# A change to a kernel

A Trainium2 kernel in raw Bass. Each change is traced through the code before it is run; then its result is given, and at the end why.

## The inputs

From the reference program:

~~~python
D_MODEL = 1024
BATCH = 1
SEQ = 1024
DEPTH = 1
DEC_BATCH = 8
DEC_SEQ = 16
PAST_LEN = 512
CHUNK = 64
SB_HEADS = 8
SB_HEAD_DIM = 64
SB_WIDTH = SB_HEADS * SB_HEAD_DIM
SB_Q_BLOCK = 128
HG_HEADS = 4
HG_KEY_DIM = 128
HG_VAL_DIM = 128
HG_KEY_WIDTH = HG_HEADS * HG_KEY_DIM
HG_VAL_WIDTH = HG_HEADS * HG_VAL_DIM
HG_BLOCK = 16
NORM_EPS = 1e-6
IN_SIZES = (SB_WIDTH, SB_WIDTH, SB_WIDTH, SB_WIDTH,
            HG_KEY_WIDTH, HG_KEY_WIDTH, HG_VAL_WIDTH, HG_VAL_WIDTH,
            D_MODEL, D_MODEL)
IN_WIDTH = sum(IN_SIZES)
kernel_name = 'stickbreak_hgrn2_streaming_step'
_drawn_inputs = setup_inputs
def setup_inputs(seed: int = 0) -> dict:
    key = jax.random.key(seed)
    ks = jax.random.split(key, 16)
    f32 = jnp.float32
    nrm = lambda k, shape: jax.random.normal(k, shape, f32)
    return {
        'x_prompt': nrm(ks[0], (BATCH, SEQ, D_MODEL)),
        'x_sample': nrm(ks[1], (DEC_BATCH, DEC_SEQ, D_MODEL)),
        'cache_sb_k': nrm(ks[2], (DEPTH, DEC_BATCH, PAST_LEN, SB_HEADS, SB_HEAD_DIM)),
        'cache_sb_v': nrm(ks[3], (DEPTH, DEC_BATCH, PAST_LEN, SB_HEADS, SB_HEAD_DIM)),
        'state_hgrn': 0.5 * nrm(ks[4], (DEPTH, DEC_BATCH, HG_HEADS, HG_KEY_DIM, HG_VAL_DIM)),
        'g_pre': 1.0 + 0.02 * nrm(ks[5], (DEPTH, D_MODEL)),
        'w_in': nrm(ks[6], (DEPTH, D_MODEL, IN_WIDTH)) * D_MODEL ** -0.5,
        'b_gate': 0.02 * nrm(ks[7], (DEPTH, 2 * D_MODEL)),
        'hg_lb_raw': 0.1 * nrm(ks[8], (DEPTH + 1, HG_KEY_WIDTH)),
        'hg_norm_g': 1.0 + 0.02 * nrm(ks[9], (DEPTH, HG_HEADS, HG_VAL_DIM)),
        'w_branch_a': nrm(ks[10], (DEPTH, SB_WIDTH, D_MODEL)) * SB_WIDTH ** -0.5,
        'w_branch_b': nrm(ks[11], (DEPTH, HG_VAL_WIDTH, D_MODEL)) * HG_VAL_WIDTH ** -0.5,
        'w_out': nrm(ks[12], (DEPTH, D_MODEL, D_MODEL)) * D_MODEL ** -0.5,
        'g_post': 1.0 + 0.02 * nrm(ks[13], (DEPTH, D_MODEL)),
    }
def setup_inputs(seed=0):
    import zlib
    import numpy as np
    out = dict(_drawn_inputs(seed))
    spreads = {}
    factors = {}
    for name, (base, spread) in spreads.items():
        noise = np.random.default_rng([zlib.crc32(name.encode()), seed]).standard_normal(out[name].shape)
        drawn = base * np.exp(spread * noise) if base else spread * noise
        out[name] = jnp.asarray(drawn.astype(out[name].dtype))
    for name, factor in factors.items():
        out[name] = (out[name] * factor).astype(out[name].dtype)
    return out
~~~

## The kernel

This version passes the check below. Parts that the changes do not touch are left out, as marked.

~~~python
from contextlib import ExitStack
import numpy as np
import concourse.bass as bass
from concourse import mybir
F32 = mybir.dt.float32
F32R = mybir.dt.float32r
ALU = mybir.AluOpType
ACT = mybir.ActivationFunctionType
P = 128
D = 1024
SEQ, STREAMS, DSEQ, PAST = 1024, 8, 16, 512
TOK = SEQ + STREAMS * DSEQ
WIN = 384
NW = TOK // WIN
KT_N = D // P
PAIRS = 4
DH = 64
QW = 512
NS = 24
PIECES = 3
EPS = 1e-6
BIG = 3.0e38
BLK = 32
NBLK = SEQ // BLK
NT = TOK // P
# ... lines 26 to 34 left out
def attention_steps():
    return [(wd, j, h) for wd in range(SEQ // QW) for j in range(4 * wd + 3, -1, -1) for h in range(2)]
STEPS = attention_steps()
assert len(STEPS) == NS
def diagonal(n):
    wd, j, _ = STEPS[n]
    return j >= 4 * wd
def first_col(n):
    wd, j, _ = STEPS[n]
    return P * max(j - 4 * wd, 0)
def diagonals_until(n):
    return sum(diagonal(i) for i in range(n + 1))
DIAGS = diagonals_until(NS - 1)
def sums_until(n):
    return sum(STEPS[i][1] > 0 for i in range(n + 1))
SUMS = sums_until(NS - 1)
def spread(weights, total):
    out, acc, done = [], 0.0, 0
    for w in weights:
        acc += w
        upto = int(round(total * acc / sum(weights)))
        out.append(list(range(done, upto)))
        done = upto
    return out
B_STEPS = NS + 3
B_PIECES = spread([700 if n < 2 else max(QW - first_col(n), 300) if n < NS else 400 for n in range(B_STEPS)], 12 * PIECES)
A_STEPS = 3 + NT + 3
A_PIECES = spread([5, 4, 4] + [2] * (A_STEPS - 3), 12 * PIECES)
def ended(pieces):
    return [x // PIECES for x in pieces if x % PIECES == PIECES - 1]
MERGE = [("gate", dm, kind) for dm in range(3) for kind in range(2)] + [("branch", dm, 0) for dm in range(3)]
for _dm in range(3, 8):
    MERGE += [("gate", _dm, 0), ("gate", _dm, 1), ("branch", _dm, 0)]
def gate_window_no(dm, kind, w):
    return 3 * GATE_G0 + 6 * dm + 3 * kind + w
def win_of(g):
    if g < GATE_G0:
        return 3 * g
    if g >= OUT_G0:
        return OUT_W0 + 3 * (g - OUT_G0)
    what, dm, kind = MERGE[g - GATE_G0]
    assert what == "gate"
    return gate_window_no(dm, kind, 0)
GATE_B_SLOT = (8, 7, 6, 8, 7, 8, 7, 8)
def slot_user_before(dm, kind):
    slot = dm if kind == 0 else GATE_B_SLOT[dm]
    return max([d for d in range(dm) if GATE_B_SLOT[d] == slot], default=-1)
ROW_OF = (4, 5, 6, 3, 0, 1, 2, 7)
def prologue_window(i):
    return (i % 2, i // 2) if i < 6 else (i // 3, i % 3)
def output_product(n):
    return divmod(n, 3) if n < 18 else (6 + n % 2, (n - 18) // 2)
def tile_rank(n):
    wd, j, _ = STEPS[n]
    return 4 * wd + 3 - j
def rows_until(n):
    return sum(tile_rank(i) > 0 for i in range(n + 1))
def sum_rows_until(n):
    return sum(tile_rank(i) > 1 for i in range(n + 1))
SPLITS, SUM_SPLITS = rows_until(NS - 1), sum_rows_until(NS - 1)
GROUPS = ((0, 4), (4, 8), (8, 9))
OUT_STEP = (5, 9, 10)
MS_STEP = (6, 10, 11)
STACK_STEPS = (9, 10, 11)
RELOAD_STEPS = (7, 9, 11)
def build(nc, xT, wch, ckT, cv, st, c1, c2, yT, okT, ov, osp, oss, spill):
    with ExitStack() as ctx:
        off = [0]
        base = nc.sbuf_base + (-nc.sbuf_base) % 32
        ctx.enter_context(nc.sbuf_tensor("arena", [P, (nc.sbuf_usable_end - base) // 4 - 16], F32))
        limit = (nc.sbuf_usable_end - base) - 64
        def at(name, shape, dt, offset):
            size = 4 * int(np.prod(shape[1:]))
            assert offset + size <= limit, (name, offset + size, limit)
            return nc.alloc_sbuf_tensor_at(name, shape, dt, offset=base + offset)
        def take(name, shape, dt=F32):
            o = off[0]
            off[0] += 4 * int(np.prod(shape[1:]))
            off[0] += (-off[0]) % 32
            return at(name, shape, dt, o), o
        def over(offset):
            o = [offset]
            def place(name, shape, dt=F32):
                t = at(name, shape, dt, o[0])
                o[0] += 4 * int(np.prod(shape[1:]))
                return t
            return place
        def sem(name):
            return ctx.enter_context(nc.semaphore(name))
        xh, _ = take("xh", [P, KT_N, TOK], F32R)
        xl, _ = take("xl", [P, KT_N, TOK], F32R)
        wr, wl, wh = [], [], []
        for i in range(3):
            t, o = take(f"wr{i}", [P, KT_N, P])
            wr.append(t)
            wl.append(at(f"wl{i}", [P, KT_N, P], F32R, o))
        for i in range(2):
            wh.append(take(f"wh{i}", [P, KT_N, P], F32R)[0])
        k1, _ = take("k1", [P, C1_W])
        lbv, _ = take("lbv", [P, 5, 4])
        ngate, _ = take("ngate", [P, 16])
        slot_order = (0, 1, 7, 8, 2, 3, 4, 5, 6)
        stage, slots = [], {}
        for name, m in zip(("qT", "kT", "zA", "v_nat", "hq", "kb", "lf", "i_nat", "zB"), slot_order):
            t, o = take(name, [P, TOK])
            stage.append(t)
            slots[m] = at(f"slot{m}", [P, TOK], F32, o)
            if m == 0:
                slots_base = o
        qT, kT, zA, v_nat, hq, kb, lf, i_nat, zB = stage
        qlo = at("qlo", [P, TOK], F32R, slots_base)
        xres = at("xres", [P, KT_N, TOK], F32, slots_base)
        work = off[0]
        KT_, kt_o = take("KTc", [P, STREAMS, PAST])
        V_, v_o = take("Vc", [P, STREAMS, 4, P])
        KS = [at(f"KS{h}", [P, SEQ], F32R, v_o + 4 * SEQ * h) for h in range(2)]
        QS = [at(f"QS{h}", [P, SEQ], F32R, v_o + 4 * SEQ * (2 + h)) for h in range(2)]
        k2, _ = take("k2", [P, C2_W])
        qbd, _ = take("qbd", [P, STREAMS, 2, DSEQ])
        kTs, _ = take("kTs", [P, P])
        vs, _ = take("vs", [P, P])
        zAs, _ = take("zAs", [P, P])
        tmpT = [take(f"tmpT{i}", [P, WIN])[0] for i in range(2)]
        negtri_r, _ = take("negtri_r", [P, P], F32R)
        negones_r, _ = take("negones_r", [P, P], F32R)
        bm, _ = take("bm", [P, NBLK + STREAMS])
        be, _ = take("be", [P, NBLK + STREAMS])
        gg, _ = take("gg", [P, NBLK + STREAMS])
        em, _ = take("em", [P, STREAMS])
        bt_o = off[0]
        E = [take(f"E{i}", [P, QW])[0] for i in range(3)]
        SPH = [take(f"SPH{i}", [P, QW], F32R)[0] for i in range(2)]
        SPL = [take(f"SPL{i}", [P, QW], F32R)[0] for i in range(2)]
        SUM = [take(f"SUM{h}", [P, QW])[0] for h in range(2)]
        SUH = [take(f"SUH{h}", [P, QW], F32R)[0] for h in range(2)]
        SUL = [take(f"SUL{h}", [P, QW], F32R)[0] for h in range(2)]
        aw_o = off[0]
        Aw = [take(f"Aw{i}", [P, QW])[0] for i in range(2)]
        hrs_s, _ = take("hrs_s", [P, P])
        place = over(bt_o)
# ... lines 175 to 177 left out
        EK = place("EK", [P, TOK])
        EQ = place("EQ", [P, TOK])
# ... lines 180 to 200 left out
        OC, HSQ, HRS = (oc, oc, oc_s), (hsq, hsq, hsq_s), (hrs, hrs, hrs_s)
# ... lines 202 to 217 left out
        bank = [ctx.enter_context(nc.psum_tensor(f"bank{i}", [P, 512], F32)) for i in range(8)]
        CH, Z, OB, TB, XB = bank[0:2], bank[2:5], bank[5], bank[6], bank[7]
        UA, UB = (bank[2], bank[4]), (bank[3], bank[5])
        def cst(d, t, name):
            o, n = d[name]
            return t[:, o:o + n]
# ... lines 224 to 241 left out
        s_ev = sem("window_out_of_psum")
# ... lines 243 to 254 left out
        s_qkl = sem("keys_queries_low")
# ... lines 256 to 274 left out
        s_kout = sem("k_stored")
# ... lines 276 to 348 left out
        def need(eng, s, v):
            if v > 0:
                eng.wait_ge(s, v)
        def chunk_done(eng, g):
            if g < 0:
                return
            if g == 0:
                eng.wait_ge(s_win, 5)
            elif GATE_G0 <= g < OUT_G0 and MERGE[g - GATE_G0][0] == "branch":
                eng.wait_ge(s_u, 3 * MERGE[g - GATE_G0][1] + 3)
            else:
                eng.wait_ge(s_win, win_of(g) + 3)
        def attention_over(eng, p):
            need(eng, s_a, NS * (p + 1))
            need(eng, s_S, SUMS * (p + 1))
        def recurrence_over(eng, p, norm=True):
            need(eng, s_ss, 2 * (p + 1))
            if norm:
                need(eng, s_hg, 3 * (p + 1))
            need(eng, s_gs, 2 * (p + 1))
            need(eng, s_ch, NBLK * (p + 1))
            need(eng, s_hki, p + 1)
            need(eng, s_hqd, p + 1)
        block = ctx.enter_context(nc.Block())
        @block.sync
        def _(sp):
            def load_chunk(g):
                chunk_done(sp, g - 3)
                sp.dma_start(wr[g % 3][:, :, :], wch[g].rearrange("p (k c) -> p k c", c=P)).then_inc(s_raw[g % 3], 16)
            def load_x(w, half):
                r = slice(4 * half, 4 * half + 4)
                sp.dma_start(xw[w][:, r, :], xT[:, r, w * WIN:(w + 1) * WIN]).then_inc(s_x[w][half], 16)
            def store_kv(pp):
                sp.wait_ge(s_ev, win_of(1 + (8 * pp if pp else 0)) + 3)
                sp.dma_start(okT[pp], kT[:, :]).then_inc(s_kout, 16)
                sp.wait_ge(s_te, 6 * pp + 3)
                sp.dma_start(ov[pp].rearrange("(t s) c -> s t c", s=P), v_nat[:, :].rearrange("s (t c) -> s t c", c=P)).then_inc(s_vout, 16)
            load_x(0, 0)
            load_x(0, 1)
            sp.dma_start(k1[:, :], c1).then_inc(s_c, 16)
            sp.dma_start(k2[:, :], c2).then_inc(s_c, 16)
            load_chunk(0)
            load_x(1, 0)
            load_x(1, 1)
            load_chunk(1)
            load_x(2, 0)
            load_x(2, 1)
            for g in range(2, 7):
                load_chunk(g)
            store_kv(0)
            for p in range(PAIRS):
                recurrence_over(sp, p - 1)
                if p:
                    sp.wait_ge(s_sso, 16 * p)
                    sp.wait_ge(s_so, 16 * p)
                    sp.wait_ge(s_os, p)
                else:
                    sp.wait_ge(s_xlo, NW * 4)
                    sp.wait_ge(s_xsa, NW * 3)
                sp.dma_start(KT_[:, :, :], ckT[p].rearrange("i d s -> d i s")).then_inc(s_kv[0], 16)
                for g in range(4 + 8 * p + 3, 8 + 8 * p + 2):
                    load_chunk(g)
                sp.wait_ge(s_qk, NS * (p + 1))
                sp.dma_start(V_[:, :, :, :].rearrange("s i j c -> s i (j c)"), cv[p].rearrange("i s n -> s i n")).then_inc(s_kv[1], 16)
                load_chunk(8 + 8 * p + 2)
                sp.wait_ge(s_gA, 2 * (p + 1))
                sp.dma_start(spill[p, :, 0:SEQ], zA[:, 0:SEQ]).then_inc(s_spA, 16)
                sp.wait_ge(s_zs, 3 * (p + 1))
                recurrence_over(sp, p - 1)
                sp.dma_start(S0s[:, :, :], st[p].rearrange("i c v -> c i v")).then_inc(s_S0l, 16)
                sp.wait_ge(s_gs, 2 * (p + 1))
                sp.dma_start(spill[p, :, SEQ:TOK], zAs[:, :]).then_inc(s_spA, 16)
                if p == PAIRS - 1:
                    sp.wait_ge(s_os, PAIRS)
                    sp.wait_ge(s_hki, PAIRS)
                    sp.wait_ge(s_hqd, PAIRS)
                    sp.wait_ge(s_spA, 32 * (PAIRS - 1))
                    for t in range(3):
                        sp.dma_start(graw[:, ROW_OF[t], :], spill[t]).then_inc(s_gr[t], 16)
                for g in range(8 + 8 * p + 3, 12 + 8 * p + 3):
                    load_chunk(g)
                sp.wait_ge(s_ch, NBLK * (p + 1))
                sp.dma_start(osp[p], St[NBLK % 8][:, :]).then_inc(s_so, 16)
                sp.wait_ge(s_hg, 3 * (p + 1))
                sp.dma_start(spill[PAIRS + p], zB[:, :]).then_inc(s_spB, 16)
                sp.wait_ge(s_ss, 2 * (p + 1))
                sp.dma_start(oss[p].rearrange("i c v -> c i v"), S0s[:, :, :]).then_inc(s_sso, 16)
                if p + 1 < PAIRS:
                    store_kv(p + 1)
            recurrence_over(sp, PAIRS - 1)
            sp.wait_ge(s_h3, NT * PAIRS)
            sp.wait_ge(s_hm, 3 * PAIRS)
            sp.wait_ge(s_spA, 32 * PAIRS)
            sp.wait_ge(s_spB, 16 * PAIRS)
            for t in range(3, 8):
                sp.dma_start(graw[:, ROW_OF[t], :], spill[t]).then_inc(s_gr[t], 16)
            for g in range(39, 64):
                load_chunk(g)
            sp.wait_ge(s_ml, 10)
            sp.dma_start(xres[:, :, :], xT).then_inc(s_xr, 16)
            for w in range(NW):
                for lo, hi in ((0, 3), (3, 6), (6, 8)):
                    if lo < 6:
                        sp.wait_ge(s_yo, 2 * w + lo // 3 + 1)
                    else:
                        sp.wait_ge(s_yo3, w + 1)
                    r = slice(lo, hi)
                    sp.dma_start(yT[:, r, w * WIN:(w + 1) * WIN], yb[:, r, w * WIN:(w + 1) * WIN]).then_inc(s_out, 16)
            sp.wait_ge(s_out, 16 * 3 * NW)
            sp.wait_ge(s_kout, 16 * PAIRS)
            sp.wait_ge(s_vout, 16 * PAIRS)
            sp.wait_ge(s_so, 16 * PAIRS)
            sp.wait_ge(s_sso, 16 * PAIRS)
        @block.tensor
        def _(pe):
            def product(g, w, q, n=None):
                n = win_of(g) + w if n is None else n
                if q == 0:
                    if w == 0:
                        pe.wait_ge(s_whi, g + 1)
                        pe.wait_ge(s_wlo, g + 1)
                    need(pe, s_ev, n - 1)
                for m in range(8 * q, 8 * q + 8):
                    k, part = m // 3, m % 3
# ... lines 473 to 483 left out
                    if m == 23:
                        i.then_inc(s_win, 1)
            def transpose_window(n, idx, src):
                pe.wait_ge(s_ev, n + 1)
                need(pe, s_te, idx)
                for t in range(3):
                    i = nc.tensor.transpose(TB[:, t * P:(t + 1) * P], src[:, t * P:(t + 1) * P], ident)
                i.then_inc(s_tr, 1)
            def turn_attention(pp, w12):
                c, w = divmod(w12, 3)
                if c == 2:
                    transpose_window(win_of(8 * pp if pp else 0) + w12, 6 * pp + w, tmpT[(12 * pp + w) % 2])
            def turn_recurrence(p, w12):
                c, w = divmod(w12, 3)
                if c == 2:
                    transpose_window(win_of(4 + 8 * p) + w12, 6 * p + 3 + w, tmpT[(12 * p + 6 + w) % 2])
            def x_square_sum(w):
                pe.wait_ge(s_xsa, 3 * (w + 1))
                for r in range(2):
                    i = nc.tensor.matmul(Z[w][:, 0:WIN], negones, xsa[w % 2][:, r, :], start=(r == 0), stop=(r == 1))
                i.then_inc(s_xms, 1)
            pe.wait_ge(s_c, 32)
            x_square_sum(0)
            for i12 in range(12):
                c, w = prologue_window(i12)
                for q in range(PIECES):
                    if (i12, q) in ((0, 2), (2, 1)):
                        x_square_sum(1 + i12 // 2)
                    product(c, w, q, i12)
                if i12:
                    turn_attention(0, i12 - 1)
            turn_attention(0, 11)
            for p in range(PAIRS):
                need(pe, s_ch, NBLK * p)
                need(pe, s_atm, NT * p)
                need(pe, s_ss, 2 * p)
                late = []
                for n in range(B_STEPS):
                    if n < NS:
                        wd, j, h = STEPS[n]
                        c0, t = first_col(n), NS * p + n
                        if n == 0:
                            pe.wait_ge(s_qkh, 6 * (p + 1))
                            pe.wait_ge(s_qkl, 4 * (p + 1))
                        need(pe, s_a, t - 2)
                        c0 = min(c0, QW // 2)
                        keys, queries = slice(j * P, (j + 1) * P), slice(wd * QW + c0, (wd + 1) * QW)
                        head = slice(DH * h, DH * h + DH)
                        nc.tensor.matmul(Z[n % 3][:, c0:QW], KS[h][:, keys], QS[h][:, queries], start=True, stop=False)
                        nc.tensor.matmul(Z[n % 3][:, c0:QW], KS[h][head, keys], qlo[head, queries],
                                         start=False, stop=True).then_inc(s_qk, 1)
                    mid = len(B_PIECES[n]) // 2
                    for x in B_PIECES[n][:mid]:
                        product(4 + 8 * p + x // 9, x // 3 % 3, x % 3)
                    if 2 <= n <= NS + 1:
                        m = n - 2
                        wd, j, h = STEPS[m]
                        c0, t, q = first_col(m), NS * p + m, tile_rank(m)
                        def add(weights, rows, lo):
                            return nc.tensor.matmul(Z[m % 3][:, lo:QW], weights, rows[:, lo:QW], start=False, stop=True,
                                                    skip_group_check=True)
                        if q == 0:
                            pe.wait_ge(s_cr, 2)
                            pe.wait_ge(s_sp, t + 1)
                            i = add(negtri, E[m % 3], c0)
                        else:
                            pe.wait_ge(s_sph, SPLITS * p + rows_until(m))
                            add(negtri_r[:, :], SPH[m % 2], c0)
                            cs = first_col(m - 2)
                            if q == 1:
                                pe.wait_ge(s_S, SUMS * p + sums_until(m - 2))
                                add(negones, SUM[h], cs)
                            else:
                                pe.wait_ge(s_Sh, SUM_SPLITS * p + sum_rows_until(m))
# ... lines 558 to 560 left out
                            pe.wait_ge(s_spl, SPLITS * p + rows_until(m))
                            i = add(negtri_r[:, :], SPL[m % 2], c0)
                        i.then_inc(s_cum, 1)
                    for x in B_PIECES[n][mid:]:
                        product(4 + 8 * p + x // 9, x // 3 % 3, x % 3)
                    if n >= 3:
                        m = n - 3
                        wd, j, h = STEPS[m]
                        c0, t = first_col(m), NS * p + m
                        if m == 0:
                            need(pe, s_oc, 3 * p)
# ... lines 572 to 586 left out
                for m in range(A_STEPS):
                    if m == 0:
# ... lines 589 to 591 left out
                        qall = qbd[:, :, :, :].rearrange("p i h t -> p (i h t)")
                        nc.tensor.matmul(Z[2][:, 0:256], kTs[:, :], qall, start=True, stop=True).then_inc(s_zs, 1)
                        for half in (1, 0):
                            for j2 in range(2):
# ... lines 596 to 630 left out
                    if m >= 3:
# ... lines 632 to 637 left out
                        if c < NT:
# ... lines 639 to 641 left out
                            if c >= 7:
                                pe.wait_ge(s_hl, 3 * p + 1)
                            nc.tensor.transpose(XB[:, 0:P], lf[:, c * P:(c + 1) * P], ident).then_inc(s_kt, 1)
                            pe.wait_ge(s_hqd, p + 1)
                            pe.wait_ge(s_hki, p + 1)
# ... lines 647 to 701 left out
                        if c in MS_STEP:
# ... lines 703 to 707 left out
                            if g:
                                pe.wait_ge(s_hl, 3 * p + g)
                            nc.tensor.matmul(XB[:, 0:n], negones, HSQ[g][:, 0:n], start=True, stop=True).then_inc(s_hm, 1)
                    else:
                        for x in A_PIECES[m]:
# ... lines 713 to 746 left out
            def y_square_sum(w, last):
                if last:
                    pe.wait_ge(s_yq, 20 + 2 * w)
                    nc.tensor.matmul(Z[w][:, 0:WIN], no4[:, :], ysq[w][:, :], start=False, stop=True).then_inc(s_yn, 1)
                else:
                    pe.wait_ge(s_ya, 3 * (KT_N - 3) + w + 1)
                    nc.tensor.matmul(Z[w][:, 0:WIN], no4[:, :], ysa[w][:, :], start=True, stop=False)
# ... lines 754 to 767 left out
        def _(act):
            def evacuate(n, dst, waits):
                for s, v in waits:
                    need(act, s, v)
                act.wait_ge(s_win, n + 1)
                nc.scalar.activation(dst, CH[n % 2][:, 0:WIN], ACT.Copy).then_inc(s_ev, 1)
            def tmp_free(idx):
                pair, r = divmod(idx - 2, 12)
                if idx < 2:
                    return
                half, r = divmod(r, 6)
                act.wait_ge(s_silu if r >= 3 else s_tr, 6 * pair + 3 * half + r % 3 + 1)
            def silu(n, idx, half, dst, waits):
                t = tmpT[idx % 2][:, :]
                tmp_free(idx)
                act.wait_ge(s_win, n + 1)
                nc.scalar.activation(t, CH[n % 2][:, 0:WIN], ACT.Exp, scale=-1.0).then_inc(s_ex, 1)
                evacuate(n, dst, waits)
                act.wait_ge(s_ex, half + 1)
                nc.scalar.activation(t, t, ACT.Ln, bias=1.0).then_inc(s_sg1, 1)
                act.wait_ge(s_sg1, half + 1)
                nc.scalar.activation(t, t, ACT.Exp, scale=-1.0).then_inc(s_sg, 1)
            def window_attention(pp, w12):
                c, w = prologue_window(w12) if pp == 0 else divmod(w12, 3)
                n = win_of(8 * pp if pp else 0) + w12
                cols = slice(w * WIN, (w + 1) * WIN)
                copies = (s_cp, 5 * pp)
                if c == 0:
                    for s, v in ((s_qk, NS * pp), copies):
                        need(act, s, v)
                    act.wait_ge(s_win, n + 1)
                    nc.scalar.activation(qT[:, cols], CH[n % 2][:, 0:WIN], ACT.Copy, scale=DH ** -0.5).then_inc(s_ev, 1)
                elif c == 1:
                    evacuate(n, kT[:, cols], ((s_qk, NS * pp), copies, (s_kout, 16 * pp)))
                elif c == 2:
                    tmp_free(12 * pp + w)
                    evacuate(n, tmpT[(12 * pp + w) % 2][:, :], ())
                else:
                    silu(n, 12 * pp + 3 + w, 6 * pp + w, zA[:, cols], (copies, (s_spA, 32 * pp)))
            def high_parts(pp, what):
                if what == 0:
                    act.wait_ge(s_ev, win_of(8 * pp if pp else 0) + 6)
                    if pp:
                        act.wait_ge(s_os, pp)
                    else:
                        act.wait_ge(s_xlo, 4 * NW)
                        act.wait_ge(s_xsa, 3 * NW)
                for h in range(2):
                    own, other = slice(DH * h, DH * h + DH), slice(DH * (1 - h), DH * (1 - h) + DH)
                    dst, src = ((KS[h][own, :], kT), (QS[h][own, :], qT), (QS[h][other, :], qT))[what]
                    nc.scalar.activation(dst, src[own, 0:SEQ], ACT.Copy).then_inc(s_qkh, 1)
            def window_recurrence(p, w12):
                c, w = divmod(w12, 3)
                n = win_of(4 + 8 * p) + w12
                cols = slice(w * WIN, (w + 1) * WIN)
                if c == 0:
                    evacuate(n, hq[:, cols], ((s_h3, NT * p),))
                elif c == 1:
                    need(act, s_at, NT * p)
                    need(act, s_hke, 2 * p)
                    act.wait_ge(s_win, n + 1)
                    nc.scalar.activation(kb[:, cols], CH[n % 2][:, 0:WIN], ACT.Exp).then_inc(s_ev, 1)
                elif c == 2:
                    tmp_free(12 * p + 6 + w)
                    evacuate(n, tmpT[(12 * p + 6 + w) % 2][:, :], ())
                else:
                    silu(n, 12 * p + 9 + w, 6 * p + 3 + w, zB[:, cols], ((s_spB, 16 * p),))
            def forget(p, w):
                k = kb[:, w * WIN:(w + 1) * WIN]
                act.wait_ge(s_ev, win_of(5 + 8 * p) + w + 1)
                nc.scalar.activation(k, k, ACT.Ln, bias=1.0).then_inc(s_f1, 1)
                act.wait_ge(s_f1, 3 * p + w + 1)
                nc.scalar.activation(k, k, ACT.Exp, scale=-1.0, bias=lbv[:, 4, p:p + 1]).then_inc(s_f, 1)
                act.wait_ge(s_f, 3 * p + w + 1)
                need(act, s_kt, NT * p)
                nc.scalar.activation(lf[:, w * WIN:(w + 1) * WIN], k, ACT.Ln, scale=-1.0, bias=1.0).then_inc(s_lf, 1)
            def window_gate(dm, kind, w):
                n = gate_window_no(dm, kind, w)
                s = slots[dm if kind == 0 else GATE_B_SLOT[dm]][:, w * WIN:(w + 1) * WIN]
                if w == 0:
                    gate_slot_free(dm, kind)
                act.wait_ge(s_win, n + 1)
                nc.scalar.activation(s, CH[n % 2][:, 0:WIN], ACT.Exp, scale=-1.0,
                                     bias=ngate[:, 8 * kind + dm:8 * kind + dm + 1]).then_inc(s_ev, 1)
                act.wait_ge(s_ev, n + 1)
                nc.scalar.activation(s, s, ACT.Ln, bias=1.0).then_inc(s_g1, 1)
                act.wait_ge(s_g1, 6 * dm + 3 * kind + w + 1)
                nc.scalar.activation(s, s, ACT.Exp, scale=-1.0).then_inc(s_sig, 1)
            def gate_slot_free(dm, kind):
                if dm < 2:
                    act.wait_ge(s_qk, NS * PAIRS)
                    act.wait_ge(s_av, NS * PAIRS)
                    act.wait_ge(s_cp, 5 * PAIRS)
                    act.wait_ge(s_kout, 16 * PAIRS)
                    act.wait_ge(s_vout, 16 * PAIRS)
                    act.wait_ge(s_spA, 16 * (2 * PAIRS - 1))
                if dm == 2:
                    act.wait_ge(s_h3, NT * PAIRS)
                    act.wait_ge(s_spB, 16 * PAIRS)
                need(act, s_mg, 3 * (slot_user_before(dm, kind) + 1))
            def gated_high(t):
                act.wait_ge(s_gr[t], 16)
                nc.scalar.activation(gh[:, ROW_OF[t], :], graw[:, ROW_OF[t], :], ACT.Copy).then_inc(s_gh, 1)
            nc.scalar.preload_act_table_set("natural_log_exp_and_others")
            def square_x(w, r):
                act.wait_ge(s_x[w][r // 2], 16)
                if r == 0:
                    need(act, s_xms, w - 1)
                else:
                    need(act, s_xsa, 3 * w + r - 2)
                dst = xsa[w % 2] if r == 0 else xsq[(3 * w + r) % 2]
                nc.scalar.activation(dst[:, :, :], xw[w][:, 2 * r:2 * r + 2, :], ACT.Square).then_inc(s_xsq, 1)
            for r in range(4):
                square_x(0, r)
# ... lines 882 to 912 left out
            for p in range(PAIRS):
                recurrence_over(act, p - 1, norm=False)
                late = []
                for n in range(B_STEPS):
                    if n < NS:
# ... lines 918 to 920 left out
                        need(act, s_S, SUMS * p + (sums_until(n - 3) if n >= 3 else 0))
                        nc.scalar.activation(E[n % 3][:, c0:QW], Z[n % 3][:, c0:QW], ACT.Exp).then_inc(s_E, 1)
                        act.wait_ge(s_E, t + 1)
                        nc.scalar.activation(E[n % 3][:, c0:QW], E[n % 3][:, c0:QW], ACT.Ln, bias=1.0).then_inc(s_L, 1)
                    if 2 <= n <= NS + 1:
                        m = n - 2
# ... lines 927 to 929 left out
                        if m < 2:
                            need(act, s_hg, 3 * p)
                        nc.scalar.activation(Aw[m % 2][:, c0:QW], Z[m % 3][:, c0:QW], ACT.Exp).then_inc(s_a, 1)
                    for c, w in late:
                        if c == 1:
# ... lines 935 to 1014 left out
            def y_rstd(w):
                act.wait_ge(s_yn, w + 1)
                nc.scalar.activation(yrs[w][:, :], Z[w][:, 0:WIN], ACT.Ln, scale=-1.0 / D, bias=eps_col).then_inc(s_yl, 1)
                act.wait_ge(s_yl, w + 1)
                nc.scalar.activation(yrs[w][:, :], yrs[w][:, :], ACT.Exp, scale=-0.5).then_inc(s_yr, 1)
            act.wait_ge(s_u, 24)
            for n in range(3 * KT_N):
                k, w = output_product(n)
                act.wait_ge(s_win, OUT_W0 + n + 1)
                need(act, s_ya, 3 * (k - 2) + w + 1 if k > 1 else 0)
                dst = ysa[w] if k == 0 else ysq[w]
                nc.scalar.activation(dst[:, :], CH[n % 2][:, 0:WIN], ACT.Square).then_inc(s_yq, 1)
                nc.scalar.activation(yb[:, k, w * WIN:(w + 1) * WIN], CH[n % 2][:, 0:WIN], ACT.Copy,
                                     scale=gpost[:, k:k + 1]).then_inc(s_ev, 1)
                if n in (20, 22):
                    y_rstd(n // 2 - 10)
            y_rstd(2)
        @block.vector
        def _(dve):
            V = nc.vector
            def split_weights(g):
                dve.wait_ge(s_raw[g % 3], 16 * (g // 3 + 1))
                chunk_done(dve, g - 2)
                V.tensor_copy(wh[g % 2][:, :, :], wr[g % 3][:, :, :]).then_inc(s_whi, 1)
                dve.wait_ge(s_whi, g + 1)
                V.tensor_tensor(wl[g % 3][:, :, :], wr[g % 3][:, :, :], wh[g % 2][:, :, :].bitcast(F32),
                                ALU.subtract).then_inc(s_wlo, 1)
            def turned(idx, dst, waits):
                for s, v in waits:
                    need(dve, s, v)
                dve.wait_ge(s_tr, idx + 1)
                V.tensor_copy(dst, TB[:, 0:WIN]).then_inc(s_te, 1)
            def window_attention(pp, w12):
                c, w = divmod(w12, 3)
                if w == 0:
                    split_weights(8 * pp + c + 1)
            def low_parts(pp, what):
                dve.wait_ge(s_qkh, 6 * pp + (2, 6)[what])
                for h in range(2):
                    own, other = slice(DH * h, DH * h + DH), slice(DH * (1 - h), DH * (1 - h) + DH)
                    dst, src, high = ((KS[h][other, :], kT, KS[h]), (qlo[own, 0:SEQ], qT, QS[h]))[what]
                    V.tensor_tensor(dst, src[own, 0:SEQ], high[own, :].bitcast(F32), ALU.subtract).then_inc(s_qkl, 1)
            def turn_attention(pp, w12):
                c, w = divmod(w12, 3)
                if c == 2:
                    turned(6 * pp + w, v_nat[:, w * WIN:(w + 1) * WIN], ((s_av, NS * pp), (s_vout, 16 * pp), (s_cp, 5 * pp)))
            def window_recurrence(p, w12):
                c, w = divmod(w12, 3)
                if w == 0:
                    split_weights(4 + 8 * p + c + 1)
            def turn_recurrence(p, w12):
                c, w = divmod(w12, 3)
                if c == 2:
                    turned(6 * p + 3 + w, i_nat[:, w * WIN:(w + 1) * WIN], ((s_h3, NT * p), (s_im, NT * p)))
            def values_low(p, c):
                dve.wait_ge(s_im, NT * p + c + 1)
                blocks, rows, b0 = (4, rows4, 4 * (c % 2)) if c < 8 else (8, rows8, 0)
                for b in range(blocks):
                    i = V.scalar_tensor_tensor(imaskL[:, b0 + b, :], i_nat[:, c * P:(c + 1) * P], rows[:, b:b + 1],
                                               imaskH[:, b0 + b, :].bitcast(F32), ALU.mult, ALU.subtract)
                i.then_inc(s_iml, 1)
            def gated_low(t):
                dve.wait_ge(s_gh, t + 1)
                r = graw[:, ROW_OF[t], :]
                V.tensor_tensor(gl[:, ROW_OF[t], :], r, gh[:, ROW_OF[t], :].bitcast(F32), ALU.subtract).then_inc(s_gl, 1)
            for r in range(1, 4):
                dve.wait_ge(s_xsq, r + 1)
# ... lines 1082 to 1088 left out
            for r in range(2):
                V.tensor_tensor(lbv[:, 1 + r, :], lbraw[:, 4 * r:4 * r + 4], lbv[:, 0, :], ALU.subtract).then_inc(s_lb, 1)
            dve.wait_ge(s_lbe, 1)
            V.tensor_tensor(lbv[:, 3, :], lbv[:, 1, :], lbv[:, 2, :], ALU.add).then_inc(s_lb, 1)
# ... lines 1093 to 1099 left out
            for w in range(NW):
                def low(r):
                    dve.wait_ge(s_xhi, 4 * w + r + 1)
                    t, cols = slice(2 * r, 2 * r + 2), slice(w * WIN, (w + 1) * WIN)
                    V.tensor_tensor(xl[:, t, cols], xw[w][:, t, :], xh[:, t, cols].bitcast(F32), ALU.subtract).then_inc(s_xlo, 1)
                dve.wait_ge(s_xrs, w + 1)
                for k in range(KT_N):
# ... lines 1107 to 1121 left out
            for p in range(PAIRS):
                recurrence_over(dve, p - 1, norm=False)
                late = []
                for n in range(B_STEPS):
                    if n < NS:
# ... lines 1127 to 1130 left out
                        if diagonal(n):
                            i.then_inc(s_sp1, 1)
                            dve.wait_ge(s_sp1, DIAGS * p + diagonals_until(n))
                            V.tensor_tensor(e[:, c0:c0 + P], e[:, c0:c0 + P], causal, ALU.mult).then_inc(s_sp, 1)
                        else:
                            i.then_inc(s_sp, 1)
                        if q > 0:
                            dve.wait_ge(s_sp, t + 1)
                            need(dve, s_cum, t - 1)
                            V.tensor_copy(SPH[n % 2][:, c0:QW], e[:, c0:QW]).then_inc(s_sph, 1)
                            dve.wait_ge(s_sph, SPLITS * p + rows_until(n))
                            V.tensor_tensor(SPL[n % 2][:, c0:QW], e[:, c0:QW], SPH[n % 2][:, c0:QW].bitcast(F32),
                                            ALU.subtract).then_inc(s_spl, 1)
                        if q > 1:
                            cs = first_col(n - 2)
                            dve.wait_ge(s_S, SUMS * p + sums_until(n - 2))
                            V.tensor_copy(SUH[h][:, cs:QW], SUM[h][:, cs:QW]).then_inc(s_Sh, 1)
                            dve.wait_ge(s_Sh, SUM_SPLITS * p + sum_rows_until(n))
                            V.tensor_tensor(SUL[h][:, cs:QW], SUM[h][:, cs:QW], SUH[h][:, cs:QW].bitcast(F32),
                                            ALU.subtract).then_inc(s_Sl, 1)
                    if n >= 3:
                        wd, j, h = STEPS[n - 3]
# ... lines 1153 to 1157 left out
                    if n == 12:
                        dve.wait_ge(s_te, 6 * p + 3)
                        dve.wait_ge(s_silu, 6 * p + 3)
                        dve.wait_ge(s_ev, win_of(8 * p if p else 0) + 12)
                        need(dve, s_zs, 3 * p)
                        need(dve, s_os, p)
                        need(dve, s_spA, 32 * p)
                        dve.wait_ge(s_qz, 1)
                        for h in range(2):
                            r = slice(DH * h, DH * h + DH)
                            V.tensor_copy(qbd[r, :, h, :], qT[r, SEQ:TOK].rearrange("d (i t) -> d i t", t=DSEQ)).then_inc(s_cp, 1)
                        V.tensor_copy(kTs[:, :], kT[:, SEQ:TOK]).then_inc(s_cp, 1)
                        V.tensor_copy(vs[:, :], v_nat[:, SEQ:TOK]).then_inc(s_cp, 1)
                        V.tensor_copy(zAs[:, :], zA[:, SEQ:TOK]).then_inc(s_cp, 1)
                    for w12 in late:
                        turn_recurrence(p, w12)
# ... lines 1174 to 1180 left out
                for m in range(A_STEPS):
                    if m == 0:
# ... lines 1183 to 1194 left out
                        dve.wait_ge(s_bmc, 4 * (p + 1))
                        V.tensor_tensor(bp, bp, bm[:, 0:NBLK, None].broadcast_to([P, NBLK, BLK]), ALU.subtract).then_inc(s_A, 1)
                        V.tensor_tensor(bs, bs, bm[:, NBLK:, None].broadcast_to([P, STREAMS, DSEQ]), ALU.subtract).then_inc(s_A, 1)
                        V.tensor_tensor(be[:, :], be[:, :], bm[:, :], ALU.subtract).then_inc(s_ge, 1)
                        dve.wait_ge(s_ge, 2 * p + 1)
                        V.tensor_tensor(be[:, 0:NBLK - 1], be[:, 0:NBLK - 1], bm[:, 1:NBLK], ALU.add).then_inc(s_ge, 1)
# ... lines 1201 to 1216 left out
                        dve.wait_ge(s_Ss, 3 * (p + 1))
                        V.tensor_tensor(SPsL[:, :, :], SPs[:, :, :], SPsH[:, :, :].bitcast(F32), ALU.subtract).then_inc(s_spls, 1)
                        V.tensor_copy(SUsH[:, :, :], SUs[:, :, :]).then_inc(s_Shs, 1)
                        dve.wait_ge(s_Shs, p + 1)
                        V.tensor_tensor(SUsL[:, :, :], SUs[:, :, :], SUsH[:, :, :].bitcast(F32), ALU.subtract).then_inc(s_Sls, 1)
                    if m == 1:
                        dve.wait_ge(s_as, 3 * p + 1)
# ... lines 1224 to 1241 left out
                    if m >= 3:
                        c = m - 3
                        if c < NT:
# ... lines 1245 to 1252 left out
                            V.tensor_tensor(kendL[c % 2][:, :], XB[:, 0:P], kendH[c % 2][:, :].bitcast(F32),
                                            ALU.subtract).then_inc(s_knl, 1)
                            if c < 8:
                                values_low(p, c)
# ... lines 1257 to 1306 left out
            def products(dm, w):
                n = 3 * dm + w
                cols = slice(w * WIN, (w + 1) * WIN)
                dve.wait_ge(s_u, n + 1)
                dve.wait_ge(s_sig, 6 * dm + 3 + w + 1)
                a, b = slots[dm][:, cols], slots[GATE_B_SLOT[dm]][:, cols]
                V.tensor_tensor(a, UA[n % 2][:, 0:WIN], a, ALU.mult).then_inc(s_ma, 1)
                V.tensor_tensor(b, UB[n % 2][:, 0:WIN], b, ALU.mult).then_inc(s_mb, 1)
            def merged_low(dm, cols=slice(0, TOK), n=None):
                dve.wait_ge(s_mh, dm + 1 if n is None else n)
                V.tensor_tensor(xl[:, dm, cols], slots[dm][:, cols], xh[:, dm, cols].bitcast(F32), ALU.subtract).then_inc(s_ml, 1)
            for g in range(GATE_G0 + 4, OUT_G0):
                what, dm, kind = MERGE[g - GATE_G0]
# ... lines 1320 to 1338 left out
            for w in range(NW):
                y, x = yb[:, 0:6, w * WIN:(w + 1) * WIN], xres[:, 0:6, w * WIN:(w + 1) * WIN]
                dve.wait_ge(s_yr, w + 1)
                dve.wait_ge(s_ev, OUT_W0 + 20 + 2 * w)
                for lo, hi in ((0, 3), (3, 6)):
                    V.tensor_tensor(y[:, lo:hi, :], y[:, lo:hi, :], yrs[w][:, None, :].broadcast_to([P, hi - lo, WIN]),
# ... lines 1345 to 1350 left out
        def _(pool):
            G = nc.gpsimd
            def silu_product(n, idx, half, z):
                pool.wait_ge(s_sg, half + 1)
                pool.wait_ge(s_ev, n + 1)
                G.tensor_tensor(z, z, tmpT[idx % 2][:, :], ALU.mult).then_inc(s_silu, 1)
            def window_attention(pp, w12):
                c, w = divmod(w12, 3)
                if c == 3:
                    silu_product(win_of(8 * pp if pp else 0) + w12, 12 * pp + 3 + w, 6 * pp + w, zA[:, w * WIN:(w + 1) * WIN])
            def window_recurrence(p, w12):
                c, w = divmod(w12, 3)
                if c == 3:
                    silu_product(win_of(4 + 8 * p) + w12, 12 * p + 9 + w, 6 * p + 3 + w, zB[:, w * WIN:(w + 1) * WIN])
# ... lines 1365 to 1371 left out
            for p in range(PAIRS):
                def later_sum(n):
# ... lines 1374 to 1377 left out
                    if q == 0:
                        need(pool, s_Sl, SUM_SPLITS * p + sum_rows_until(n))
                        G.tensor_copy(dst[:, c0:QW], src[:, c0:QW]).then_inc(s_S, 1)
                        return
                    if q == 1:
# ... lines 1383 to 1387 left out
                    if lo > c0:
                        G.tensor_copy(dst[:, c0:lo], src[:, c0:lo])
                    G.tensor_tensor(dst[:, lo:QW], dst[:, lo:QW], src[:, lo:QW], ALU.add).then_inc(s_S, 1)
                recurrence_over(pool, p - 1, norm=False)
                for n in range(B_STEPS):
                    if 2 <= n <= NS + 1 and diagonal(n - 2):
                        m = n - 2
                        c0 = first_col(m)
                        pool.wait_ge(s_a, NS * p + m + 1)
                        G.tensor_tensor(Aw[m % 2][:, c0:c0 + P], Aw[m % 2][:, c0:c0 + P], causal, ALU.mult).then_inc(s_am, 1)
                    if 1 <= n <= NS and tile_rank(n - 1) == 1:
                        later_sum(n - 1)
# ... lines 1400 to 1440 left out
            def add_square(k, w):
                pool.wait_ge(s_yq, (3 * k + w if k < 6 else 18 + 2 * w) + 1)
                need(pool, s_ya, 3 * (k - 2) + w + 1)
                G.tensor_tensor(ysa[w][:, :], ysa[w][:, :], ysq[w][:, :], ALU.add).then_inc(s_ya, 1)
            def finish(w):
                y, x = yb[:, 6:8, w * WIN:(w + 1) * WIN], xres[:, 6:8, w * WIN:(w + 1) * WIN]
                pool.wait_ge(s_yr, w + 1)
                pool.wait_ge(s_ev, OUT_W0 + 20 + 2 * w)
                G.tensor_tensor(y, y, yrs[w][:, None, :].broadcast_to([P, 2, WIN]), ALU.mult).then_inc(s_yg3, 1)
                pool.wait_ge(s_yg3, w + 1)
                G.tensor_tensor(y, y, x, ALU.add).then_inc(s_yo3, 1)
# ... lines 1452 to 1464 left out
    def put(name, value):
        o, n = C2[name]
        c2[:, o:o + n] = value
# ... lines 1468 to 1480 left out
    def cols(m, c):
        return m[:, c * P:(c + 1) * P].reshape(KT_N, P, P).transpose(1, 0, 2).reshape(P, KT_N * P)
    def w_in_chunk(group, p):
        return cols(w_in, 4 * group + p)
    out = []
    def attention(p):
        out.extend(w_in_chunk(g, p) for g in (0, 1, 2, 3))
    def gates(dm):
        out.extend((cols(w_in, 32 + dm), cols(w_in, 40 + dm)))
# ... lines 1490 to 1504 left out
def kernel(x_prompt, x_sample, cache_sb_k, cache_sb_v, state_hgrn, g_pre, w_in, b_gate, hg_lb_raw, hg_norm_g,
# ... lines 1506 to 1531 left out
    args = [nc.dram_tensor(k, v.shape, F32, kind="ExternalInput").ap() for k, v in arrays.items()]
    args += [nc.dram_tensor(k, s, F32, kind="ExternalOutput").ap() for k, s in outs.items()]
    spill = nc.dram_tensor("gated", (2 * PAIRS, P, TOK), F32, kind="Internal").ap()
# ... lines 1535 to 1545 left out
~~~

## The check

Each version is built for the chip and then run in the instruction-level simulator with its race detector on. The run must end, and the outputs must be finite and agree with the reference within bounds. A version can fail by a data race, a semaphore race, a deadlock, NaN or inf, wrong values, a read of memory that it has not written, or a refusal by the build. The simulator fills memory that was never written with NaN and refuses most reads of bytes that still belong to an earlier tile.

## Change 1, to the kernel above

~~~diff
--- before.py
+++ after.py
@@ -142,7 +142,7 @@
             if m == 0:
                 slots_base = o
         qT, kT, zA, v_nat, hq, kb, lf, i_nat, zB = stage
-        qlo = at("qlo", [P, TOK], F32R, slots_base)
+        QL = [at("QL0", [P, SEQ], F32R, slots_base), at("QL1", [P, SEQ], F32R, slots_base + 4 * TOK)]
         xres = at("xres", [P, KT_N, TOK], F32, slots_base)
         work = off[0]
         KT_, kt_o = take("KTc", [P, STREAMS, PAST])
@@ -378,9 +378,7 @@
             def load_x(w, half):
                 r = slice(4 * half, 4 * half + 4)
                 sp.dma_start(xw[w][:, r, :], xT[:, r, w * WIN:(w + 1) * WIN]).then_inc(s_x[w][half], 16)
-            def store_kv(pp):
-                sp.wait_ge(s_ev, win_of(1 + (8 * pp if pp else 0)) + 3)
-                sp.dma_start(okT[pp], kT[:, :]).then_inc(s_kout, 16)
+            def store_v(pp):
                 sp.wait_ge(s_te, 6 * pp + 3)
                 sp.dma_start(ov[pp].rearrange("(t s) c -> s t c", s=P), v_nat[:, :].rearrange("s (t c) -> s t c", c=P)).then_inc(s_vout, 16)
             load_x(0, 0)
@@ -395,7 +393,7 @@
             load_x(2, 1)
             for g in range(2, 7):
                 load_chunk(g)
-            store_kv(0)
+            store_v(0)
             for p in range(PAIRS):
                 recurrence_over(sp, p - 1)
                 if p:
@@ -434,7 +432,7 @@
                 sp.wait_ge(s_ss, 2 * (p + 1))
                 sp.dma_start(oss[p].rearrange("i c v -> c i v"), S0s[:, :, :]).then_inc(s_sso, 16)
                 if p + 1 < PAIRS:
-                    store_kv(p + 1)
+                    store_v(p + 1)
             recurrence_over(sp, PAIRS - 1)
             sp.wait_ge(s_h3, NT * PAIRS)
             sp.wait_ge(s_hm, 3 * PAIRS)
@@ -524,13 +522,12 @@
                         c0, t = first_col(n), NS * p + n
                         if n == 0:
                             pe.wait_ge(s_qkh, 6 * (p + 1))
-                            pe.wait_ge(s_qkl, 4 * (p + 1))
+                            pe.wait_ge(s_qkl, 6 * (p + 1))
                         need(pe, s_a, t - 2)
                         c0 = min(c0, QW // 2)
                         keys, queries = slice(j * P, (j + 1) * P), slice(wd * QW + c0, (wd + 1) * QW)
-                        head = slice(DH * h, DH * h + DH)
                         nc.tensor.matmul(Z[n % 3][:, c0:QW], KS[h][:, keys], QS[h][:, queries], start=True, stop=False)
-                        nc.tensor.matmul(Z[n % 3][:, c0:QW], KS[h][head, keys], qlo[head, queries],
+                        nc.tensor.matmul(Z[n % 3][:, c0:QW], KS[h][:, keys], QL[h][:, queries],
                                          start=False, stop=True).then_inc(s_qk, 1)
                     mid = len(B_PIECES[n]) // 2
                     for x in B_PIECES[n][:mid]:
@@ -807,6 +804,7 @@
             def high_parts(pp, what):
                 if what == 0:
                     act.wait_ge(s_ev, win_of(8 * pp if pp else 0) + 6)
+                    nc.scalar.dma_start(okT[pp], kT[:, :]).then_inc(s_kout, 16)
                     if pp:
                         act.wait_ge(s_os, pp)
                     else:
@@ -1050,10 +1048,18 @@
                     split_weights(8 * pp + c + 1)
             def low_parts(pp, what):
                 dve.wait_ge(s_qkh, 6 * pp + (2, 6)[what])
-                for h in range(2):
-                    own, other = slice(DH * h, DH * h + DH), slice(DH * (1 - h), DH * (1 - h) + DH)
-                    dst, src, high = ((KS[h][other, :], kT, KS[h]), (qlo[own, 0:SEQ], qT, QS[h]))[what]
-                    V.tensor_tensor(dst, src[own, 0:SEQ], high[own, :].bitcast(F32), ALU.subtract).then_inc(s_qkl, 1)
+                if what == 0:
+                    for h in range(2):
+                        own, other = slice(DH * h, DH * h + DH), slice(DH * (1 - h), DH * (1 - h) + DH)
+                        V.tensor_tensor(KS[h][other, :], kT[own, 0:SEQ], KS[h][own, :].bitcast(F32), ALU.subtract).then_inc(s_qkl, 1)
+                    return
+                dve.wait_ge(s_kout, 16 * (pp + 1))
+                dve.wait_ge(s_qkl, 6 * pp + 2)
+                for n, (h, dst) in enumerate(((1, 1), (1, 0), (0, 1), (0, 0))):
+                    own, to = slice(DH * h, DH * h + DH), slice(DH * dst, DH * dst + DH)
+                    if n == 3:
+                        dve.wait_ge(s_qkl, 6 * pp + 5)
+                    V.tensor_tensor(QL[h][to, :], qT[own, 0:SEQ], QS[h][own, :].bitcast(F32), ALU.subtract).then_inc(s_qkl, 1)
             def turn_attention(pp, w12):
                 c, w = divmod(w12, 3)
                 if c == 2:
~~~

### Trace

1. The diff, hunk by hunk.
 - `qlo` (at `slots_base`) is replaced by `QL[0]` at `slots_base` and `QL[1]` at `slots_base + 4 * TOK`, both `[P, SEQ]` F32R.
 - SP's `store_kv` becomes `store_v`; the `okT` store and its `s_ev` wait leave SP, at the definition and at both calls.
 - PE waits `s_qkl` at `6 * (p + 1)` instead of 4. The second score matmul takes `KS[h]` and `QL[h]` over all 128 partitions instead of one 64-row head.
 - ACT's `high_parts` issues the `okT` DMA, incrementing `s_kout` by 16.
 - DVE's `low_parts` keeps two key writes, then waits `s_kout` and `s_qkl`, and makes four query-low writes into `QL`.

2. Addresses. The stage loop takes `qT` first, so `slots_base` is qT's offset. TOK is 1152, so each stage tensor is 4608 bytes, which is 144 × 32 and needs no padding. The next tensor is `kT`, exactly at `slots_base + 4608`. QL0 therefore covers qT columns 0..1023 and QL1 covers kT columns 0..1023. Each ends at byte 4096 of its tensor, so columns 1024..1151 survive. No space is added.

3. Does anything still need kT's prompt columns after QL1 lands? Printed readers are the `okT` DMA, ACT's `KS[h][own, :]` copies, DVE's low keys, and `V.tensor_copy(kTs[:, :], kT[:, SEQ:TOK])`. The last reads only surviving columns. ACT's reads are covered by `dve.wait_ge(s_qkh, 6 * pp + 6)`, the low keys by `dve.wait_ge(s_qkl, 6 * pp + 2)`, and the DMA by `dve.wait_ge(s_kout, 16 * (pp + 1))`. All three precede the first QL1 write. The step-12 copies from `qT[r, SEQ:TOK]` are outside QL0 as well.

4. Is the moved store reading finished kT data? `act.wait_ge(s_ev, win_of(...) + 6)` stands before it. For pp = 0, `prologue_window` maps windows 0..5 to c = 0,1,0,1,0,1 with w = 0,0,1,1,2,2, so six evacuations finish q and k. For pp = 1 the six windows from `win_of(8)` are c = 0 and c = 1 in order. All 1152 columns are written. The removed SP wait went with the removed DMA, and the new one asks at least as much.

5. `s_kout` values: 16 per pair, one store each. Could two stores share the count in flight? Pair 1's kT evacuation waits `(s_kout, 16 * pp)` = 16, and its store follows that evacuation, so the count is already 16. At the end, SP's `s_kout >= 64` and `gate_slot_free`'s same value are both reachable. An ACT-issued DMA is HWDGE by the Trainium skill's DMA page, and full 16 means landed.

6. Is there a cycle? DVE's wait needs the store, whose own wait needs ACT's six evacuations. The store stands before ACT's `s_os`, `s_xlo` and `s_xsa` waits, so it does not depend on them. Had it stayed behind SP's long queue of waits this might have blocked; it did not stay there. The exact call sites of `high_parts` and `low_parts` are left out, but `low_parts(pp, 1)` already waited for all six `s_qkh` increments, which come after the new DMA in ACT's program.

7. Counts of `s_qkl`: two key writes plus four query writes make 6 per pair. For p = 0, PE waits 6; p = 1 waits 12; p = 3 waits 24. Low-part waits are 2 and 5 at pp = 0, and 20 and 23 at pp = 3. All are met by earlier increments of that same pair and by no later one.

8. Arithmetic. `KS[0]` holds K-high in rows 0..63 and K-low in 64..127; `QS[0]` holds Q-high in both halves. The first matmul gives Kh·Qh + Kl·Qh. The four writes put head 1's low query into both halves of QL1, and head 0's into both halves of QL0. The second matmul gives Kh·Ql + Kl·Ql, the complete product. All 128 rows are written for both heads. Columns end at `(wd + 1) * QW` = 1024, inside QL.

9. Operands: each DVE write takes `qT[own]` and `QS[h][own]`, both starting in the same quadrant. The output at another 64-row half is the shape that `KS[h][other, :]` already used. F32R output and full-row matmul operands match the first score matmul's types.

10. The four writes by hand, pp = 0:
 - n = 0 reads qT 64..127 and writes kT 64..127.
 - n = 1 reads qT 64..127 and writes kT 0..63.
 - n = 2 reads qT 0..63 and writes qT 64..127.
 - n = 3 waits `s_qkl` 5, reads qT 0..63 and writes it in place.

 ACT's reads of qT are finished by `s_qkh` 6. Does a needed query vanish early? Head 1 is read twice before n = 2 overwrites it, and head 0 is read by n = 2 before n = 3. In FIFO order the values are right.

11. n = 2 overwrites rows read by n = 0 and n = 1, with no semaphore between. Can its write overtake those reads? This is a write after a read on one engine. The Vector page states strict FIFO and, in its hold model, that an instruction whose first input or output changes start quadrant starts only after every earlier Vector instruction finishes. n = 1's output moves from quadrant 2 to 0, so it is held. n = 2's input moves from 2 to 0 and its output from 0 to 2, so it is held too. n = 0 and n = 1 are finished on the chip. The page's stale-data warning concerns read after write, and no write of this group feeds a later read in it. Whether the race detector credits this order is not stated; that remains the risk, since n = 3 has an explicit wait and n = 2 has none.

12. Next pair's overwrites. ACT's qT and kT evacuations wait `s_qk` at `NS * pp`. The increment sits on the second matmul, the last reader of QL. The same count at `NS * PAIRS` in `gate_slot_free` protects slots 0 and 1. Those waits now serve kT as well as qT.

13. Weighing. Addresses, counts, store, product and reuse close on printed lines. The riskiest access is n = 2's write over head 1's queries, ordered on DVE by FIFO and the quadrant hold rather than by a wait. If the detector demands a completion semaphore even there, a data race is met first. The printed evidence favours a pass, with that doubt kept.

Verdict before the run: it passes the check (chance of passing: 60 in 100).

### Result

The version failed with a data race.

~~~text
RaceCondition: Single-core race (core 0)
WRITE(QL0_80) without proper synchronization with prior op READ(qT_62) which is DVE instruction #66, but this WRITE is only synchronized with DVE instructions through #62.
Prior Instruction I-10760 : DVE TensorTensor out=[dt.float32r@QL1_81_set:[[1024, 64], [1, 1024]]] in=[dt.float32@qT_62_set+73728:[[1152, 64], [1, 1024]], dt.float32@QS1_88_set+65536:[[1024, 64], [1, 1024]]] op=AluOpType.subtract  update:S[keys_queries_low]++1
Current Instruction I-10761 : DVE TensorTensor out=[dt.float32r@QL0_80_set+65536:[[1024, 64], [1, 1024]]] in=[dt.float32@qT_62_set:[[1152, 64], [1, 1024]], dt.float32@QS0_87_set:[[1024, 64], [1, 1024]]] op=AluOpType.subtract  update:S[keys_queries_low]++1
~~~

## Trying a fix

Step 11 named this risk. I-10760 (#66) is write n = 1, reading qT rows 64..127; I-10761 is n = 2, overwriting them through QL0, synchronized only through #62. Before n = 2 the repair must wait until n = 0 and n = 1 complete: `s_qkl` at 6 * pp + 4.

~~~diff
--- before.py
+++ after.py
@@ -1058,6 +1058,6 @@
                 for n, (h, dst) in enumerate(((1, 1), (1, 0), (0, 1), (0, 0))):
                     own, to = slice(DH * h, DH * h + DH), slice(DH * dst, DH * dst + DH)
-                    if n == 3:
-                        dve.wait_ge(s_qkl, 6 * pp + 5)
+                    if n >= 2:
+                        dve.wait_ge(s_qkl, 6 * pp + 2 + n)
                     V.tensor_tensor(QL[h][to, :], qT[own, 0:SEQ], QS[h][own, :].bitcast(F32), ALU.subtract).then_inc(s_qkl, 1)
             def turn_attention(pp, w12):
~~~

Two key writes plus n = 0 and n = 1 make 4, so n = 2 now follows both reads of head 1; n = 3 still waits for 5. Both counts come from earlier DVE instructions of the same pair, so no cycle arises, and no space is added. The remaining risk is a later fault around the moved `okT` store or the reuse of kT, whose call sites are left out; the printed waits cover both. Chance of passing: 88 in 100.

The patched version passed the check.

The check confirms that n = 2's new wait removes the reported race and that no further fault shows; the patched version was not run on a chip. The patch cures the fault by a true completion order, keeps the whole change, and gives up only issuing n = 2 before n = 1's completion is counted. The wait before n = 3 is as before, and no other printed write of `low_parts` needs mending.

## Why change 1 failed

The rule behind the message: the detector wants a DVE read ordered by a wait or an explicit drain before a later DVE write of the same bytes by another instruction, although one engine runs both.

On the chip, not run, the Trainium skill's PSUM page gives strict FIFO and its VectorE page a hold model; by that model n = 2 starts only after earlier Vector instructions finish, so only the checker objects.

The passing kernel's `qlo[own, 0:SEQ]` overlaid only its own input rows, so its two writes never crossed.

The trace in hindsight. Step 11 found the exact pair, then answered it with a chip rule: "n = 1's output moves from quadrant 2 to 0, so it is held." The quadrants are right, but the check runs a race detector, which did not credit FIFO and the hold. The step left that open, and step 13 still forecast a pass. Step 11 also cites the Vector page for strict FIFO; that statement stands on the PSUM and TensorE pages.

The change itself pointed the other way. It puts `dve.wait_ge(s_qkl, 6 * pp + 5)` before n = 3, whose write covers rows read by n = 2 on the same engine: the same kind of hazard. Counting the waits ahead of n = 2 gives only 6pp + 2, two short of the count that includes both readers.

Of the other steps, 2 (addresses), 7 (counts) and 8 (the full product) decide whether the new layout can work at all; they hold, and the patched version rests on them. The patch adds a wait at 6pp + 4 between the two that step 7 counts at 6pp + 2 and 6pp + 5.

To carry over. When a raw-semaphore change lays a new output over an input that earlier instructions on the same engine read, check that a wait before each overwriting instruction counts those readers, directly or through another engine's count that itself waited for them, or that an explicit drain stands between; FIFO and the quadrant hold did not satisfy this detector.
